# Gated state-space layer with causal convolution, window pooling and MLP

A Trainium2 kernel in Tile, and a series of changes to it. Each change is traced through the code, then its result is given.

The kernel runs 384 tokens, 256 of one prefill sequence and eight decode sequences of 16, through pooling, a gated state-space scan over eight groups and an MLP. Weights stream through `wpool`, are split into high and low fp32r parts, and are multiplied on TensorE into PSUM tiles of the tags `mm` and `ss`. In each group, `conv_in` and `taps` form the convolved inputs, and `turned` sends those of x and B through `t_scr` so that tokens lie on partitions. For a `Pair` of four heads, `eside` and `fside` form `S.E` from decays and the masked product `D.cbm`, `xside` scales `S.xT` by columns of `tok`, and `t_Y` sums `S.xdt` against `S.E` into two banks `S.Ys` in two phases. Accesses to tiles are ordered by dependency tracking, `behind` and `lump` add issue order only, and a ScalarE copy into `fence` separates the two phases of `t_Y`.

## The inputs

The reference program's inputs, by name, type and shape:

~~~text
x_prompt: float32 [1, 256, 2048]
x_sample: float32 [8, 16, 2048]
state_pool: float32 [1, 8, 15, 2048]
state_conv: float32 [1, 8, 3, 6144]
state_ssm: float32 [1, 8, 64, 64, 128]
w_in: float32 [1, 2048, 16448]
pool_w: float32 [1, 4, 512, 512]
pool_scale: float32 [1, 2048]
conv_w: float32 [1, 4, 6144]
conv_b: float32 [1, 6144]
dt_bias: float32 [1, 64]
a_log: float32 [1, 64]
d_skip: float32 [1, 64]
ssd_norm: float32 [1, 4096]
w_pool_proj: float32 [1, 2048, 2048]
w_ssd_proj: float32 [1, 4096, 2048]
w_out: float32 [1, 2048, 2048]
g_mix_pre: float32 [1, 2048]
g_mix_post: float32 [1, 2048]
w_up: float32 [1, 2048, 8192]
w_down: float32 [1, 8192, 2048]
g_mlp_pre: float32 [1, 2048]
g_mlp_post: float32 [1, 2048]
~~~

## The kernel

This version passes the check below. Parts that the changes do not touch are left out, as marked.

~~~python
from contextlib import ExitStack, contextmanager, nullcontext
import concourse.bass as bass
import concourse.tile as tile
from concourse import mybir
F32 = mybir.dt.float32
F32R = mybir.dt.float32r
I32 = mybir.dt.int32
AF = mybir.ActivationFunctionType
ALU = mybir.AluOpType
PSUM = bass.MemoryType.PSUM
DRAM = bass.MemoryType.DRAM
P = 128
T = 384
TP = 256
NB = 8
TS_ = 16
DM = 2048
KD = DM // P
G = 8
NH = 64
EPS = 1e-6
WINDOWS = (2, 4, 8, 16)
MAGIC = 1597463007.0
NWARM = 6
C_IDENT, C_ONES, C_MASK, C_CM, C_BM = 0, 128, 256, 768, 1024
C_RC, C_SCAN, C_END = 1032, 1096, 1504
V_GPRE, V_GMLP, V_PSC, V_CW, V_CB, V_NRM, V_DSK, V_DTB, V_ALOG, V_PAR, V_END = 0, 16, 32, 48, 240, 288, 320, 352, 353, 354, 384
def build(ctx, tc, io):
    nc = tc.nc
    v, s, te, gp, sy = nc.vector, nc.scalar, nc.tensor, nc.gpsimd, nc.sync
    consts = ctx.enter_context(tc.tile_pool(name="consts", bufs=1))
    wpool = ctx.enter_context(tc.tile_pool(name="wpool", bufs=3))
    psm = ctx.enter_context(tc.tile_pool(name="psm", bufs=2, space=PSUM))
    pss = ctx.enter_context(tc.tile_pool(name="pss", bufs=6, space=PSUM))
    dram = ctx.enter_context(tc.tile_pool(name="dram", bufs=1, space=DRAM))
    cst = consts.tile([P, C_END], F32, name="cst")
    onesr = consts.tile([P, P], F32R, name="onesr")
    vec = consts.tile([P, V_END], F32, name="vec")
    ident = cst[:, C_IDENT : C_IDENT + P]
    ones = cst[:, C_ONES : C_ONES + P]
    def mmtile(name):
        return psm.tile([P, 512], F32, tag="mm", name=name)
    def sstile(name):
        return pss.tile([P, 512], F32, tag="ss", name=name)
    def behind(ins):
        return nullcontext() if ins is None else tc.issue_after(ins.ins)
    cut = [None, None]
    def wfetch(src, name):
        w = wpool.tile([P, 1024], F32, tag="w", name=f"w_{name}")
        sy.dma_start(w, src)
        return w, name
    def wsplit(f):
        w, name = f
        h = wpool.tile([P, 1024], F32R, tag="wh", name=f"wh_{name}")
        l = wpool.tile([P, 1024], F32R, tag="wl", name=f"wl_{name}")
        cut[0] = s.activation(h, w, AF.Copy)
        cut[1] = v.tensor_tensor(l, w, h.bitcast(F32), ALU.subtract)
        return h, l
    def dve_later():
        return behind(cut[1])
    @contextmanager
    def later():
        with behind(cut[0]), behind(cut[1]):
            yield
    def wload(src, name):
        return wsplit(wfetch(src, name))
    def woven(a):
        return a.rearrange("p (a n) -> p n a", a=2)
    def pairs(a):
        return a.rearrange("p (n a) -> p n a", a=2)
    def even_odd(a):
        return a.rearrange("p (n a) -> p a n", a=2)
    def halves(a):
        return a.rearrange("p (a n) -> p a n", a=2)
    def mm3w(out, wh, wl, xh, xl, first, last):
        return mm3(pairs(out), wh, wl, woven(xh), woven(xl), first, last)
    def mm3(out, wh, wl, xh, xl, first, last, **how):
        te.matmul(out, wh, xh, start=first, stop=False, **how)
        te.matmul(out, wh, xl, start=False, stop=False, **how)
        return te.matmul(out, wl, xh, start=False, stop=last, **how)
    last = [None]
    bank = [mmtile]
    chain = [False]
    def half(o, q, wl_, rhs):
        h, l = wl_
        with behind(last[0] if chain[0] else None):
            for k in range(8):
                i = q * 8 + k
                c = slice(k * P, k * P + P)
                ins = mm3w(o, h[:, c], l[:, c], rhs[i][0], rhs[i][1], i == 0, i == len(rhs) - 1)
        last[0] = ins
    queue, ready = [], []
    def take(src, name):
        if not queue and not ready:
            return wload(src, name)
        while queue and len(ready) < 3:
            ready.append((queue[0][1], wload(*queue.pop(0))))
        got, hl = ready.pop(0)
        assert got == name, (got, name)
        return hl
    steps = []
    def tick():
        for todo in steps:
            todo.pop(0)()
        steps[:] = [todo for todo in steps if todo]
    def proj(units, rhs, name, hook=None):
        o = bank[0](f"pj_{name}")[:, :T]
        for q, src in enumerate(units):
            half(o, q, take(src, f"{name}_{q}"), rhs)
            if hook:
                hook()
            tick()
        return o
    def moving(o, units, lhs, tail, done, pool=None, own=0, hook=None, mid=None, held=None):
        nk = 2 * len(units)
        n = len(units)
        def mm(b, wh, wl, k, k2):
            t = slice(b * P, b * P + P)
            c = slice(k2 * 512, k2 * 512 + 512)
            mh, ml = lhs[k][0][:, t], lhs[k][1][:, t]
            out, vh, vl = pairs(o[b]), woven(wh[:, c]), woven(wl[:, c])
            te.matmul(out, mh, vh, start=k == 0 and b != held, stop=False, skip_group_check=b == held)
            te.matmul(out, mh, vl, start=False, stop=False, skip_group_check=b == held)
            last[0] = te.matmul(out, ml, vh, start=False, stop=k == nk - 1, skip_group_check=b == held)
# ... lines 125 to 133 left out
        for kp in range(n - own, n):
            f, name = wfetch(*units[kp])
            h = pool.tile([P, 1024], F32R, name=f"eh_{name}")
            l = pool.tile([P, 1024], F32R, name=f"el_{name}")
# ... lines 138 to 148 left out
    def three(name):
        return [sstile(f"{name}_{b}") for b in range(3)]
    def newton(y, a, hm):
        v.tensor_scalar(y.bitcast(I32), hm.bitcast(I32), -0.5, MAGIC - 2.0**22 - 2.0**30, ALU.mult, ALU.add)
        for _ in range(3):
            v.tensor_tensor(a, y, y, ALU.mult)
            v.tensor_tensor(a, a, hm, ALU.mult)
            v.scalar_tensor_tensor(out=y, in0=a, scalar=1.5, in1=y, op0=ALU.add, op1=ALU.mult)
        return y
    def norm_bc(pool, sumsq, n, name, after=None):
        h = pool.tile([P, T], F32R, tag="nr", name=f"nh_{name}", bufs=2)
        l = pool.tile([P, T], F32R, tag="nr", name=f"nl_{name}", bufs=2)
# ... lines 161 to 168 left out
        a = pool.tile([P, T], F32, tag="nr", name=f"na_{name}", bufs=2)
        y = pool.tile([P, T], F32, tag="nr", name=f"ny_{name}", bufs=2)
        return newton(y, a, hm)
    a_scr = [dram.tile([P, T], F32, name=f"a_scr{i}") for i in range(32)]
    ma_scr = [dram.tile([P, T], F32, name=f"ma_scr{i}") for i in range(KD)]
    gb_scr = [dram.tile([P, T], F32, name=f"gb_scr{i}") for i in range(KD)]
    t_scr = [dram.tile([T, P], F32, name=f"t_scr{i}") for i in range(40)]
    d_scr = dram.tile([P, NH], F32, name="d_scr")
    cum_scr = dram.tile([NH, T], F32, name="cum_scr")
    dec_scr = dram.tile([NH, NB], F32, name="dec_scr")
    win = io["w_in"]
    def in_units(i):
        return [win[i - 5, 0], win[i - 5, 1]]
    main = ExitStack()
    small = main.enter_context(tc.tile_pool(name="small", bufs=1, side="right"))
    xgp = main.enter_context(tc.tile_pool(name="xgp", bufs=1, side="right"))
    rstd = small.tile([P, T], F32, name="rstd")
    yx = small.tile([P, 56], F32, name="yx")[:, :3]
    xg, xr = [], []
    pha = ExitStack()
    pa = pha.enter_context(tc.tile_pool(name="pha", bufs=2, reuse_waits="tile"))
    warm = pa.tile([P, 512], mybir.dt.bfloat16, name="warm", bufs=1)
    XW = T + 512
    x0 = pa.tile([P, 928], F32, name="x0g", bufs=1)[:, : KD + XW]
# ... lines 193 to 202 left out
    def xload(k, n):
        x = pa.tile([P, n, XW], F32, name=f"xw{k}", bufs=1)
        for j in range(n):
            for c in (slice(0, cuts[1]), slice(cuts[1], XW)) if k == 1 else (slice(0, XW),):
                sy.dma_start(x[:, j, c], io["xw"][k + j][:, c])
            xr.append(x[:, j, :T])
        eu[k] = x[:, 0, T:] if n == 1 else x[:, :, T:]
    def tload(b):
        x = pa.tile([P, DM], F32, name=f"xt{b}", bufs=1)
        sy.dma_start(x, io["x_tok"][b])
        xs3.append(x)
# ... lines 214 to 225 left out
    def xsplit(k):
        x = xr[k]
        h = xgp.tile([P, T], F32R, name=f"xgh{k}")
        l = xgp.tile([P, T], F32R, name=f"xgl{k}")
# ... lines 230 to 237 left out
    def esplit(k):
        w = eu[k]
        n = 1 if k < 4 else 2
        h = wpool.tile([P, 1024], F32R, tag="wh", name=f"wh_e{k}")[:, : n * 512]
        l = wpool.tile([P, 1024], F32R, tag="wl", name=f"wl_e{k}")[:, : n * 512]
# ... lines 243 to 272 left out
    sx, hx, ax = (pa.tile([P, 3], F32, name=f"{n}x", bufs=1) for n in ("s", "h", "a"))
    def square(b, ins):
        with behind(ins):
            s.activation(xs3[b], xs3[b], AF.Square, accum_out=sx[:, b : b + 1])
# ... lines 277 to 293 left out
    dgh = pa.tile([P, 3, P], F32R, name="dgh", bufs=1)
    dgl = pa.tile([P, 3, P], F32R, name="dgl", bufs=1)
# ... lines 296 to 308 left out
    tok = small.tile([P, 11, NH], F32, name="tok")
    decb = small.tile([P, NH, NB], F32, name="decb")
    with tc.tile_pool(name="phc", bufs=1, reuse_waits="tile") as pc, tc.tile_pool(name="phc2", bufs=2, reuse_waits="tile") as pc2:
        pst = pc.tile([P, KD, NB, 15], F32, name="pst")
        gp.dma_start(pst, io["state_pool"])
        bufs = []
        for i in range(2):
            b = pc.tile([P, 640], F32, name=f"pbuf{i}")[:, :519]
            gp.memset(b[:, :15], 0.0)
            bufs.append(b)
        A = [
            (pc.tile([P, T], F32R, name=f"ah{n}"), pc.tile([P, T], F32R, name=f"al{n}")) for n in range(KD)
        ]
        dd = [[None] * 4 for _ in range(4)]
        def pool_tile(gi, k4):
# ... lines 324 to 338 left out
            stg = pc2.tile([P, 9, 15], F32, tag="stg", name=f"pstg{k}")
# ... lines 340 to 342 left out
            def rest():
                pool_rest(gi, k4, bf)
            return rest
        def pool_rest(gi, k4, bf):
# ... lines 347 to 351 left out
            while sh < w:
                nx = pc2.tile([P, 519], F32, tag="win", name=f"win{k}_{sh}")
# ... lines 354 to 356 left out
            d = pc2.tile([P, T], F32, tag="d", name=f"d{k}")
# ... lines 358 to 371 left out
            h = pc.tile([P, T], F32R, tag=f"dh{k4}", name=f"dh{k}", bufs=1)
            l = pc.tile([P, T], F32R, tag=f"dl{k4}", name=f"dl{k}", bufs=1)
# ... lines 374 to 392 left out
        def gate_a(i):
            ps = proj([io["w_ga"][i, q] for q in range(2)], xg, f"ga{i}")
            sg = pc2.tile([P, T], F32, tag="sg", name=f"sg{i}", bufs=5)
            v.tensor_tensor(halves(sg), even_odd(ps), halves(rstd), ALU.mult)
            s.activation(sg, sg, AF.Sigmoid)
            return sg
        def pool_out(i, sg):
            ps = proj([io["w_pp"][i, q] for q in range(2)], A, f"pp{i}")
            v.tensor_tensor(halves(sg), even_odd(ps), halves(sg), ALU.mult)
            gp.dma_start(ma_scr[i], sg)
        def dt_phase(pb):
            ps = mmtile("pj_dt")[:, :T]
            for q in range(2):
                w = wpool.tile([P, 1024], F32, tag="w", name=f"w_dt{q}")
                hl = wpool.tile([P, 8, 2, NH], F32R, tag="wh", name=f"wh_dt{q}")
# ... lines 408 to 415 left out
            n64 = lambda nm: pb.tile([NH, T], F32, name=nm)
# ... lines 417 to 419 left out
            nA = pb.tile([NH, 1], F32, name="nA")
# ... lines 421 to 442 left out
            tot = pb.tile([NH, 1], F32, name="tot")
            v.tensor_tensor(tot, cum[:, 127:128], cum[:, 255:256], ALU.add)
            v.tensor_scalar(nb[:, :P], cum[:, :P], cum[:, 127:128], None, ALU.subtract)
            v.tensor_scalar(we[:, :P], cum[:, :P], tot, -1.0, ALU.subtract, ALU.mult)
            v.tensor_scalar(we[:, P:TP], cum[:, P:TP], cum[:, 255:256], -1.0, ALU.subtract, ALU.mult)
            cs = cum[:, TP:].rearrange("h (b t) -> h b t", b=NB)
            last = cs[:, :, TS_ - 1 : TS_]
            v.tensor_tensor(
                we[:, TP:].rearrange("h (b t) -> h b t", b=NB), last.to_broadcast([NH, NB, TS_]), cs, ALU.subtract
            )
            s.activation(we, we, AF.Exp)
            v.tensor_tensor(dtw, dt, we, ALU.mult)
            s.activation(nb[:, TP:], cum[:, TP:], AF.Exp)
            dec = pb.tile([NH, NB], F32, name="dec")
            s.activation(dec, last.squeeze(2), AF.Exp)
            sy.dma_start(dec_scr, dec)
            sy.dma_start(decb, dec_scr.partition_broadcast(P))
            srcs = [cum[:, i * P : i * P + P] for i in range(3)] + [dt[:, i * P : i * P + P] for i in range(3)]
            srcs += [dtw[:, i * P : i * P + P] for i in range(3)] + [nb[:, :P], nb[:, TP:]]
            return srcs
        def dt_turn(srcs):
            for r in range(2):
                part = srcs[r * 8 : r * 8 + 8]
                o = sstile(f"tk{r}")
                for i, a in enumerate(part):
                    te.transpose(o[:, i * NH : i * NH + NH], a, ident[:NH, :NH])
                v.tensor_copy(
                    tok[:, r * 8 : r * 8 + len(part), :].rearrange("p a h -> p (a h)"), o[:, : len(part) * NH]
                )
                if r == 0:
                    turned_ = o.rearrange("p (a h) -> p a h", a=8)[:, 1:8:3]
                    for lo, hi in ((0, 64), (64, 0)):
                        v.tensor_copy(tok[lo : lo + 64, 1:8:3, :], turned_[hi : hi + 64])
        waiting = []
        for gi in range(4):
            for k4 in range(4):
                rest = pool_tile(gi, k4)
                if gi == 1 and k4 < 2:
                    waiting.append(rest)
                else:
                    rest()
                if gi and k4 == (gi == 1):
                    if gi == 1:
                        bank[0] = sstile
                        sg = []
                        for i in range(4):
                            sg.append(gate_a(i))
                            if waiting:
                                with later():
                                    waiting.pop(0)()
                        bank[0] = mmtile
                    pool_map(gi - 1, last[0])
        srcs = dt_phase(pc)
# ... lines 496 to 503 left out
    def gate_b(i, pool, tag, hook=None):
        ps = proj([io["w_gb"][i, q] for q in range(2)], xg, f"gb{i}", hook)
        t = pool.tile([P, T], F32, tag=tag, name=f"gbt{i}")
        with later():
            v.tensor_tensor(halves(t), even_odd(ps), halves(rstd), ALU.mult)
            s.activation(t, t, AF.Sigmoid)
        gp.dma_start(gb_scr[i], t)
    with tc.tile_pool(name="phd", bufs=2, reuse_waits="tile") as pd, tc.tile_pool(
        name="phd1", bufs=1, reuse_waits="tile"
    ) as pd1:
        cst_ = pd1.tile([P, 48, 9, 3], F32, name="cstate")
        gp.dma_start(cst_, io["state_conv"])
        cbuf = []
        for i in range(3):
            b = pd1.tile([P, 24, 19], F32, name=f"cbuf{i}")
            gp.memset(b[:, 0, :3], 0.0)
            cbuf.append(b)
        seg = lambda a: a.rearrange("p (b t) -> p b t", b=24)
        ncv = [0]
        def conv_in(ui, c, hook=None):
            ps = proj(in_units(ui), xg, f"x{c}", hook)
            b = cbuf[ncv[0] % 3]
            ncv[0] += 1
            with later():
                for a in range(2):
                    c12 = slice(a * 12, a * 12 + 12)
                    v.tensor_tensor(
                        b[:, c12, 3:],
                        even_odd(ps)[:, a].rearrange("p (b t) -> p b t", b=12),
                        seg(rstd)[:, c12],
                        ALU.mult,
                    )
            with later() if 3 < ncv[0] <= 6 else behind(silu[0]):
                s.copy(b[:, 16:, :3], cst_[:, c, 1:])
            s.copy(b[:, 1:16, :3], b[:, 0:15, 16:])
            s.copy(cst_[:, c], b[:, 15:, 16:])
            return b
        silu = [None]
        def taps(b, c, tag, nb):
            a = pd.tile([P, T], F32, tag="cacc", name=f"cacc{c}")
            w = lambda j: vec[:, V_CW + c * 4 + j : V_CW + c * 4 + j + 1]
            s.activation(seg(a), b[:, :, 0:16], AF.Copy, scale=w(0))
            for j in range(1, 4):
# ... lines 547 to 549 left out
            o = pd.tile([P, T], F32, tag=tag, name=f"xs{c}", bufs=nb)
            silu[0] = s.activation(o, a, AF.Silu, bias=vec[:, V_CB + c : V_CB + c + 1])
            return o
        def conv(ui, c, tag, nb, hook=None):
            return taps(conv_in(ui, c, hook), c, tag, nb)
        def doubled(o, src):
            for q in range(2):
                gp.dma_start(o[q::2], src.rearrange("(l t) n -> t l n", l=2))
        tokd = pd.tile([P, 2, NH], F32, name="tokd", bufs=1)
        gp.dma_start(d_scr, tok[:, 8])
        doubled(tokd, d_scr)
        def turned(src, i, o, od):
            xb, scr = [], t_scr[i]
            def turn():
                xb.append(pd.tile([P, T], F32, tag="xb", name=f"xb{i}"))
                v.transpose(xb[0], src)
            def spread():
                for q in range(4):
                    p32 = slice(q * 32, q * 32 + 32)
                    gp.dma_start(
                        scr[:, p32].rearrange("(j a) b -> a j b", a=32),
                        xb[0][p32].rearrange("p (j b) -> p j b", b=32),
                    )
            wait = [lambda: None] if i < 32 else []
            nb = o.shape[1]
            def fetch():
                gp.dma_start(o[:, 0:nb:2], scr[: nb * P].rearrange("(b t) n -> t b n", b=nb)[:, 0:nb:2])
                gp.dma_start(o[:64, 1], scr[P + 64 : TP])
                gp.dma_start(o[64:, 1], scr[P : P + 64])
                doubled(od, scr[TP:])
            steps.append(wait + [turn, spread, fetch])
        def xturned(D, g, j):
            S = D.p[j // 2]
            if j % 2 == 0:
                S.xT = pd.tile([P, 2, 3, P], F32, tag="xT", name=f"xT{S.nm}", bufs=1)
                S.xD = pd.tile([P, 2, 2, P], F32, tag="xD", name=f"xD{S.nm}", bufs=1)
            turned(D.xs[j], g * 4 + j, S.xT[:, j % 2], S.xD[:, :, j % 2])
        def lump(fn):
            with behind(last[0]):
                last[0] = fn()
        class Pair:
            pass
        def pload(S):
            S.hs = pd.tile([P, NB, 2 * P], F32, tag="hs", name=f"hs{S.nm}")
            gp.dma_start(S.hs, io["ssm"][S.qd])
        def cload(S):
            S.cbcs = []
            for q in range(2):
                cbc = pd.tile([P, 2, T], F32, tag="cbc", name=f"cbc{S.nm}_{q}")
                s.dma_start(cbc, cum_scr[S.h0 + q * 2 : S.h0 + q * 2 + 2, :].partition_broadcast(P))
                S.cbcs.append(cbc)
        def t_cb(D):
            D.cb = sstile(f"cb{D.g}")
            for sb, t0, c0, n in ((0, 0, 0, 256), (1, P, 256, P), (2, TP, T, P)):
                i = te.matmul(
                    D.cb[:, c0 : c0 + n], D.BT[:, sb * P : sb * P + P], D.CT[:, t0 : t0 + n], start=True, stop=True
                )
            return i
        def t_yi(S):
            S.yi = S.py[:, 256:]
            for c in range(4):
                for r in range(2):
                    i = te.matmul(
                        S.yi[c * 32 : c * 32 + 32, :],
                        S.D.Cm[:, r, c * 32 : c * 32 + 32],
                        S.hs[:, 2 * c + r, :],
                        start=r == 0,
                        stop=r == 1,
                    )
            return i
        def t_yT(S):
            S.Ys = []
            for q in range(2):
                Y = sstile(f"Y{S.nm}_{q}")
                i = te.transpose(Y[:, TP:T], S.yis[:, q], ident)
                S.Ys.append(Y)
            return i
        fence = small.tile([P, 1], F32, name="fence")
        sync = mybir.DependencyInfo(mybir.DependencyClass.Sync, mybir.DependencyReason.DATA)
        def t_Y(S, ph):
            if ph == 0:
                S.half = []
            else:
                f = s.copy(fence, vec[:, :1])
                for d in S.half:
                    tc.add_manual_dep(f.ins, d.ins.name, sync, reason="first halves of both banks")
            for sb, parts in enumerate(
                (
                    ((0, 0, TP, 0), (1, 64, 192, 64)),
                    ((1, TP, P, P), (0, TP + 64, 64, 192)),
                    ((0, T, 64, TP), (1, T + 64, 64, TP + 64)),
                )
            ):
                for half, e0, n, c0 in parts:
                    q = half ^ ph
                    r = slice(half * 64, half * 64 + 64)
                    for h in range(2):
                        i = te.matmul(
                            S.Ys[q][h * 64 : h * 64 + 64, c0 : c0 + n],
                            S.xdt[r, q, sb, h * 64 : h * 64 + 64],
                            S.E[r, q * 2 + h, e0 : e0 + n],
                            start=False,
                            stop=sb > 0,
                            skip_group_check=True,
                        )
                        if ph == 0:
                            S.half.append(i)
                        else:
                            tc.add_manual_dep(i.ins, f.ins.name, sync, reason="second halves of both banks")
            return i
        def t_pp(S, py):
            S.pp = py[:, :256]
            for b in range(2):
                for bl, xl in ((0, 0), (0, 1), (1, 0)):
                    i = te.matmul(
                        pairs(S.pp),
                        S.D.Bhl[:, bl, b, :],
                        S.xhl[:, xl, :, b, :].rearrange("p j n -> p n j"),
                        start=b + bl + xl == 0,
                        stop=b + bl == 2,
                        skip_group_check=True,
                    )
            return i
        def bside(D):
            D.Bhl = pd.tile([P, 2, 2, P], F32R, tag="Bhl", name=f"Bhl{D.g}", bufs=1)
            D.Bd = pd.tile([P, 2, 2, P], F32R, tag="Bd", name=f"Bd{D.g}", bufs=1)
            sign = vec[:, V_PAR + 1 : V_PAR + 2]
            with dve_later():
                s.activation(D.Bhl[:, 0], D.Bt, AF.Copy)
# ... lines 679 to 683 left out
        def cside(D):
            D.Cm = pd.tile([P, 2, P], F32, tag="Cm", name=f"Cm{D.g}", bufs=1)
            v.tensor_tensor(
                D.Cm,
                D.CT[:, TP:].unsqueeze(1).to_broadcast([P, 2, P]),
                cst[:, C_CM : C_CM + 256].rearrange("p (a t) -> p a t", a=2),
                ALU.mult,
            )
        def mside(D):
            D.cbm = pd.tile([P, 512], F32, tag="cbm", name=f"cbm{D.g}", bufs=1)
            mask = cst[:, C_MASK : C_MASK + 512]
            v.tensor_tensor(D.cbm, D.cb, mask, ALU.mult)
            for lo, hi in ((0, 64), (64, 0)):
                v.tensor_tensor(
                    D.cbm[lo : lo + 64, TP:T], D.cb[hi : hi + 64, TP:T], mask[hi : hi + 64, TP:T], ALU.mult
                )
        def yside(S):
            S.yis = pd.tile([P, 2, P], F32, tag="yis", name=f"yis{S.nm}", bufs=1)
            S.ready = v.tensor_tensor(
                S.yis.rearrange("p j (h q) -> p (j h) q", h=2),
                S.yi.rearrange("p (h q) -> p h q", h=4),
                tok[:, 10, S.h0 : S.h0 + 4].unsqueeze(2).to_broadcast([P, 4, 64]),
                ALU.mult,
            )
        def xside(S):
            S.xdt = pd.tile([P, 2, 3, P], F32, tag="xdt", name=f"xdt{S.nm}", bufs=1)
            for q in range(2):
                tv = S.xT[:, q].rearrange("p b (h q) -> p b h q", h=2)
                for o, i, nb in ((S.xdt, 3, 3), (S.xT, 6, 2)):
                    done = v.tensor_tensor(
                        o[:, q, :nb].rearrange("p b (h q) -> p b h q", h=2),
                        tv[:, :nb],
                        tok[:, i : i + nb, S.h0 + q * 2 : S.h0 + q * 2 + 2].unsqueeze(3).to_broadcast([P, nb, 2, 64]),
                        ALU.mult,
                    )
            xD = S.xD.rearrange("p l j (h q) -> p l (j h) q", h=2)
            with behind(done):
                v.tensor_tensor(
                    xD, xD, tokd[:, :, S.h0 : S.h0 + 4].unsqueeze(3).to_broadcast([P, 2, 4, 64]), ALU.mult
                )
        def hside(S):
            S.xhl = pd.tile([P, 2, 2, 2, P], F32R, tag="xhl", name=f"xhl{S.nm}", bufs=1)
            S.split = s.activation(S.xhl[:, 0], S.xT[:, :, :2], AF.Copy)
            v.tensor_tensor(S.xhl[:, 1], S.xT[:, :, :2], S.xhl[:, 0].bitcast(F32), ALU.subtract)
            S.xd = pd.tile([P, 2, 2, P], F32R, tag="xd", name=f"xd{S.nm}", bufs=1)
            with behind(S.split):
                s.activation(S.xd, S.xD, AF.Copy)
            v.scalar_tensor_tensor(
# ... lines 732 to 738 left out
        def eside(S, q):
            if q == 0:
                S.E = pd.tile([P, 4, 512], F32, tag="E", name=f"E{S.nm}", bufs=1)
# ... lines 742 to 751 left out
        def expside(S):
            s.activation(S.E, S.E, AF.Exp, scale=-1.0)
        def fside(S, h2):
            Eq = S.E[:, h2 * 2 : h2 * 2 + 2]
            with dve_later():
                v.tensor_tensor(Eq, Eq, S.D.cbm.unsqueeze(1).to_broadcast([P, 2, 512]), ALU.mult)
        def dside(S):
            hv = S.hs.rearrange("p b (h q) -> p b h q", h=4)
            dv = decb[:, S.h0 : S.h0 + 4, :].rearrange("p h b -> p b h").unsqueeze(3)
            with dve_later():
                v.tensor_tensor(hv, hv, dv.to_broadcast([P, NB, 4, 64]), ALU.mult)
        def state(S):
            def t_su():
                su = [sstile(f"su{S.nm}_{q}") for q in range(4)]
                for l in range(2):
                    for part in range(2):
                        for q in range(4):
                            t = slice(q * 32, q * 32 + 32)
                            i = te.matmul(
                                pairs(su[q][:, l * 256 : l * 256 + 256]),
                                S.D.Bd[t, part, l],
                                S.xd[t, l].rearrange("p j n -> p n j"),
                                start=part == 0,
                                stop=part == 1,
                            )
                for q in range(4):
                    hr = S.hs[:, q::4].rearrange("p h (a n) -> p h a n", a=2)
                    v.tensor_tensor(hr, hr, su[q].rearrange("p (h n a) -> p h a n", h=2, a=2), ALU.add)
                return i
            lump(t_su)
            gp.dma_start(io["new_ssm_s"][S.qd], S.hs)
        def final(S):
            D, g = S.D, S.g
            pe = pd.tile([P, 2, P], F32, tag="pe", name=f"pe{S.nm}", bufs=1)
            s.copy(pe, even_odd(S.pp))
            s.dma_start(io["new_ssm_p"][S.qd], pe.rearrange("p j n -> p (j n)"))
            if S.jp == 0:
                D.ssum = pd.tile([P, T], F32, tag="ssum", name=f"ssum{g}", bufs=1)
            for q, j in enumerate(S.js):
                x, z = D.xs[j], D.zs[j]
                v.scalar_tensor_tensor(
                    out=x,
                    in0=x,
                    scalar=vec[:, V_DSK + g * 4 + j : V_DSK + g * 4 + j + 1],
                    in1=S.Ys[q][:, :T],
                    op0=ALU.mult,
                    op1=ALU.add,
                )
                v.tensor_tensor(z, z, x, ALU.mult)
                if j == 0:
                    s.activation(D.ssum, z, AF.Square)
                else:
                    qs = pd.tile([P, T], F32, tag="ysq", name=f"ysq{g}_{j}")
                    s.activation(qs, z, AF.Square)
                    gp.tensor_tensor(D.ssum, D.ssum, qs, ALU.add)
# ... lines 807 to 815 left out
        def pair(D, jp):
            S = Pair()
            S.D, S.g, S.jp, S.js = D, D.g, jp, (jp * 2, jp * 2 + 1)
            S.nm, S.qd = f"{D.g}_{jp}", D.g * 2 + jp
            S.h0 = S.qd * 4
            return S
        chain[0] = True
        for g in range(G):
            cs = [g * 4, 32 + g, g * 4 + 1, 40 + g, g * 4 + 2, g * 4 + 3]
            names = [f"x{c}" for c in cs] + [f"z{g}_{j}" for j in range(4)]
            queue.extend((in_units(17 + g * 10 + i)[q], f"{nm}_{q}") for i, nm in enumerate(names) for q in range(2))
        queue.extend((io["w_gb"][i, q], f"gb{i}_{q}") for i in range(KD) for q in range(2))
        queue.extend((io["w_ssd"][i, q], f"sp{i}_{q}") for i in range(KD) for q in range(4))
        queue.extend((io["w_out"][nb, kp], f"wo{nb}_{kp}") for nb in range(4) for kp in range(8 if nb < 3 else 3))
        prev = None
        for g in range(G + 1):
            if g == G:
                S = prev.p[1]
# ... lines 834 to 843 left out
                def between():
                    with later():
                        for fn in work.pop(0):
                            fn()
                for i in range(4):
                    gate_b(i, pd, "cacc", between)
                py = mmtile("pp_last")
                lump(lambda: t_pp(prev.p[1], py))
                lump(lambda: t_yT(prev.p[1]))
                lump(lambda: t_Y(prev.p[1], 0))
                state(prev.p[1])
                lump(lambda: t_Y(prev.p[1], 1))
                final(prev.p[1])
                for i in range(4, 8):
                    gate_b(i, pd, "cacc")
                finish(prev)
                break
            u0 = 17 + g * 10
            D = Pair()
# ... lines 863 to 865 left out
            b0 = conv_in(u0, g * 4)
            def first():
                D.xs.append(taps(b0, g * 4, "xs", 6))
            seen = []
            def first_behind():
                seen.append(1)
                if len(seen) == 2:
                    with later():
                        first()
                    xturned(D, g, 0)
            if g:
                first()
                xside(prev.p[1])
                hside(prev.p[1])
                xturned(D, g, 0)
                eside(prev.p[1], 0)
            D.BT = conv(u0 + 1, 32 + g, "BT", 2, None if g else first_behind)
            D.Bt = pd.tile([P, 2, P], F32, tag="Bt", name=f"Bt{g}", bufs=1)
            D.BD = pd.tile([P, 2, P], F32, tag="BD", name=f"BD{g}", bufs=1)
            turned(D.BT, 32 + g, D.Bt, D.BD)
            if g:
                eside(prev.p[1], 1)
                expside(prev.p[1])
            cload(D.p[0])
            D.xs.append(conv(u0 + 2, g * 4 + 1, "xs", 6))
            xturned(D, g, 1)
            pload(D.p[0])
            if g:
                dside(prev.p[1])
                fside(prev.p[1], 0)
            D.CT = conv(u0 + 3, 40 + g, "CT", 2)
            D.done = silu[0]
            if g:
                fside(prev.p[1], 1)
            cside(D)
            b2 = conv_in(u0 + 4, g * 4 + 2)
            S = D.p[0]
            S.py = mmtile(f"py{S.nm}")
            if g:
                lump(lambda: t_pp(prev.p[1], S.py))
            lump(lambda: t_cb(D))
            if g:
                lump(lambda: t_yT(prev.p[1]))
                lump(lambda: t_Y(prev.p[1], 0))
            lump(lambda: t_yi(S))
            if g:
                lump(lambda: t_Y(prev.p[1], 1))
            mside(D)
            yside(S)
            if g:
                state(prev.p[1])
                final(prev.p[1])
            D.xs.append(taps(b2, g * 4 + 2, "xs", 6))
            with nullcontext() if g else behind(S.ready):
                xside(S)
                hside(S)
            xturned(D, g, 2)
            D.xs.append(conv(u0 + 5, g * 4 + 3, "xs", 6))
            xturned(D, g, 3)
            with nullcontext() if g else behind(D.done):
                eside(S, 0)
            def zproj(j):
                ps = proj(in_units(u0 + 6 + j), xg, f"z{g}_{j}")
                z = pd.tile([P, T], F32, tag="zs", name=f"zs{g}_{j}", bufs=8)
                with later():
                    v.tensor_tensor(halves(z), even_odd(ps), halves(rstd), ALU.mult)
                    s.activation(z, z, AF.Silu)
                D.zs.append(z)
            zproj(0)
            with nullcontext() if g else behind(S.split):
                eside(S, 1)
                expside(S)
            cload(D.p[1])
            with nullcontext() if g else behind(S.split):
                bside(D)
            dside(S)
# ... lines 942 to 946 left out
            if g:
                finish(prev)
            zproj(3)
            S1 = D.p[1]
            S1.py = mmtile(f"py{S1.nm}")
            lump(lambda: t_pp(S, S1.py))
            lump(lambda: t_yT(S))
            lump(lambda: t_Y(S, 0))
            lump(lambda: t_yi(S1))
            lump(lambda: t_Y(S, 1))
            yside(S1)
            state(S)
            final(S)
            prev = D
        gp.dma_start(io["new_conv"], cst_)
    ms_ = []
    mpool = ExitStack()
    with ExitStack() as phe:
        pe1 = phe.enter_context(tc.tile_pool(name="phe", bufs=1, reuse_waits="tile"))
        pe2 = phe.enter_context(tc.tile_pool(name="phe2", bufs=4, reuse_waits="tile"))
        pe4 = phe.enter_context(tc.tile_pool(name="phe4", bufs=2, reuse_waits="tile"))
        ab = []
        def aload():
            for i in (len(ab), len(ab) + 1):
                a = pe2.tile([P, T], F32, tag="ar", name=f"ar{i}")
                sy.dma_start(a, a_scr[i])
                h = pe1.tile([P, T], F32R, name=f"abh{i}")
                l = pe1.tile([P, T], F32R, name=f"abl{i}")
                with later():
                    s.activation(h, a, AF.Copy)
                    v.tensor_tensor(l, a, h.bitcast(F32), ALU.subtract)
                ab.append((h, l))
        for i in range(8, KD):
            gate_b(i, pe4, "gbt", aload)
        chain[0] = False
        main.close()
        mp = mpool.enter_context(tc.tile_pool(name="mp", bufs=1, side="right", reuse_waits="tile"))
        for i in range(KD):
            ma, gb = (mp.tile([P, T], F32, tag=f"{n}r", name=f"{n}r{i}", bufs=2) for n in ("ma", "gb"))
# ... lines 986 to 988 left out
            h = mp.tile([P, T], F32R, name=f"mh{i}")
            l = mp.tile([P, T], F32R, name=f"ml{i}")
# ... lines 991 to 995 left out
    res = ctx.enter_context(tc.tile_pool(name="res", bufs=1, reuse_waits="tile"))
    x1 = res.tile([P, 3, DM], F32, name="x1")
    r2 = res.tile([P, T], F32, name="r2")
    root = [None, None]
    def postnorm(pool, st, b, name, doubled=False):
        pre, ms, rt, y = (pool.tile([P, 1], F32, tag=f"n{i}", name=f"n{i}_{name}{b}", bufs=3) for i in range(4))
# ... lines 1002 to 1017 left out
    NE = 4
    pg0 = ctx.enter_context(tc.tile_pool(name="pg0", bufs=1, reuse_waits="tile"))
    xs2 = []
    def xtiles(pool, n):
        for _ in range(n):
            k = len(xs2)
            xs2.append((pool.tile([P, T], F32R, name=f"x1h{k}"), pool.tile([P, T], F32R, name=f"x1l{k}")))
    xtiles(pg0, NE)
    with tc.tile_pool(name="phf", bufs=1, side="right", reuse_waits="tile") as pf, tc.tile_pool(
        name="phf2", bufs=2, side="right", reuse_waits="tile"
    ) as pf2:
        hm = pf.tile([P, 3, DM], F32, name="hm")
        st = pf.tile([P, 3, 4], F32, name="st1")
        st2 = pf.tile([P, 3, 4], F32, name="st2")
        phk = ExitStack()
        pk = phk.enter_context(tc.tile_pool(name="phk", bufs=1, reuse_waits="tile"))
        ys = [None] * 3
        ca, cd = [None], [None]
        def act(fn):
            with behind(ca[0]):
                ca[0] = fn()
        def dve(fn):
            with behind(cd[0]):
                cd[0] = fn()
        def residual(b, i):
            xb = x1[:, b, blk(i)]
            dve(
                lambda: v.scalar_tensor_tensor(
                    out=xb, in0=hm[:, b, blk(i)], scalar=ys[b], in1=xb, op0=ALU.mult, op1=ALU.add
                )
            )
        def square(b, i):
            q = pf2.tile([P, 512], F32, tag="q", name=f"q2_{b}_{i}", bufs=1)
            act(lambda: s.activation(q, x1[:, b, blk(i)], AF.Square, accum_out=st2[:, b, i : i + 1]))
        A, L = [], []
        def turn(o, blocks, ks):
            with behind(last[0]):
                j = 0
                for k in ks:
                    for b in blocks:
                        i = te.transpose(o[:, j * P : j * P + P], x1[:, b, k * P : k * P + P], ident)
                        j += 1
            last[0] = i
        def early_turn():
            j = len(A)
            A.append(sstile(f"trm{j}"))
            turn(A[j], (0, 1), (2 * j, 2 * j + 1))
        def late_turn():
            i = len(L)
            L.append(sstile(f"trl{i}"))
            turn(L[i], (2,), range(4 * i, 4 * i + 4))
        def part(k, late):
# ... lines 1070 to 1075 left out
            return halves(o[:, i * n : i * n + n]), h, l, g1
        def hi(ks, late):
            for k in ks:
                src, h, l, g1 = part(k, late)
                act(lambda: s.activation(h, src, AF.Copy, scale=g1))
        def lo(ks, late):
            for k in ks:
                src, h, l, g1 = part(k, late)
# ... lines 1084 to 1088 left out
        def first_turns():
            early_turn()
            early_turn()
            hi(range(4), False)
            lo(range(4), False)
        for nb in range(4):
            gpo = pf2.tile([P, 512], F32, tag="gpo", name=f"gpo{nb}", bufs=1)
# ... lines 1096 to 1098 left out
            def scaled(b, nb, o, gpo):
                return v.tensor_tensor(hm[:, b, blk(nb)], o[b], gpo, ALU.mult)
            def done(b):
                q = pf2.tile([P, 512], F32, tag="q", name=f"q1_{nb}_{b}", bufs=1)
# ... lines 1103 to 1132 left out
        pga = ctx.enter_context(tc.tile_pool(name="pga", bufs=1, reuse_waits="tile"))
# ... lines 1134 to 1138 left out
        def weft(a, t):
            return halves(a)[:, :, t].rearrange("p a n -> p n a")
        def prod(ns, ks, t=slice(0, 192)):
            with behind(last[0]):
                for k in ks:
# ... lines 1144 to 1174 left out
        def chained(src, name):
            w, _ = wfetch(src, name)
            h = wpool.tile([P, 1024], F32R, tag="wh", name=f"wh_{name}")
            l = wpool.tile([P, 1024], F32R, tag="wl", name=f"wl_{name}")
            act(lambda: s.activation(h, w, AF.Copy))
            dve(lambda: v.tensor_tensor(l, w, h.bitcast(F32), ALU.subtract))
            return h, l
# ... lines 1182 to 1225 left out
        dgh = pf.tile([P, 3, P], F32R, name="dgh2")
        dgl = pf.tile([P, 3, P], F32R, name="dgl2")
# ... lines 1228 to 1244 left out
    with tc.tile_pool(name="phg", bufs=1, reuse_waits="tile") as pg, tc.tile_pool(
        name="phg2", bufs=2, reuse_waits="tile"
    ) as pg2:
        hacc = pg.tile([P, 3, DM], F32, name="hacc")
        gpo = pg.tile([P, DM], F32, name="gpo2")
        gp.dma_start(gpo, io["g_mlp_post"].partition_broadcast(P))
        s.activation(gpo, gpo, AF.Copy, scale=-0.5)
        st3 = pg.tile([P, 3, 4], F32, name="st3")
        pg.tile([P, 112], F32, name="pad_e")
        NC = 8
        for c8 in range(NC):
            hh = []
            for f8 in range(8):
                f = c8 * 8 + f8
                ps = ups[f] if f < 3 else proj([io["w_up"][f, 0], io["w_up"][f, 1]], xs2, f"up{f}")
                t = pg2.tile([P, T], F32, tag="t", name=f"ht{f}")
# ... lines 1261 to 1265 left out
                h = pg2.tile([P, T], F32R, tag=f"hh{f8}", name=f"hh{f}", bufs=1)
                l = pg2.tile([P, T], F32R, tag=f"hl{f8}", name=f"hl{f}", bufs=1)
# ... lines 1268 to 1270 left out
            for nb in range(4):
# ... lines 1272 to 1276 left out
                def done(b):
# ... lines 1278 to 1287 left out
                    q = pg2.tile([P, 512], F32, tag="q3", name=f"q3_{nb}_{b}")
# ... lines 1289 to 1292 left out
                    if b == 0:
                        pg.tile([P, 128], F32, name="pad_z")
                    z3 = pg.tile([P, 512], F32, name=f"z3_{b}")
# ... lines 1296 to 1337 left out
def _tiles(np, w, cols):
    kt = w.shape[0] // P
    return np.stack([w[:, c : c + P].reshape(kt // 8, 8, P, P).transpose(0, 2, 1, 3).reshape(kt // 8, P, 1024) for c in cols])
def _moving(np, w):
    r, c = w.shape
    return np.ascontiguousarray(
        w.reshape(r // 256, 2, P, c // 512, 256, 2).transpose(3, 0, 2, 1, 5, 4)
    ).reshape(c // 512, r // 256, P, 1024)
def kernel(**inputs):
# ... lines 1347 to 1408 left out
    io = {k: nc.dram_tensor(k, x.shape, F32, kind="ExternalInput").ap() for k, x in d.items()}
    for k, shp in outs.items():
        io[k] = nc.dram_tensor(k, shp, F32, kind="ExternalOutput").ap()
# ... lines 1412 to 1430 left out
~~~

## The check

Each version is built for the chip and then run in the instruction-level simulator with its race detector on. The run must end, and the outputs must be finite and agree with the reference within bounds. A version can fail by a data race (a PSUM bank conflict among them), a semaphore race, a deadlock, NaN or inf, wrong values, a read of memory that it has not written, or a refusal by the build. The simulator fills memory that was never written with NaN and refuses most reads of bytes that still belong to an earlier tile. Tile gives a tile its slot at its first write; tiles of one tag take their slots in the order in which the code first writes them, while other ready work may be reordered; a deadlock over slots is found when the kernel is built.

## Change 1, to the kernel above

~~~diff
--- before.py
+++ after.py
@@ -469,10 +469,6 @@
                 v.tensor_copy(
                     tok[:, r * 8 : r * 8 + len(part), :].rearrange("p a h -> p (a h)"), o[:, : len(part) * NH]
                 )
-                if r == 0:
-                    turned_ = o.rearrange("p (a h) -> p a h", a=8)[:, 1:8:3]
-                    for lo, hi in ((0, 64), (64, 0)):
-                        v.tensor_copy(tok[lo : lo + 64, 1:8:3, :], turned_[hi : hi + 64])
         waiting = []
         for gi in range(4):
             for k4 in range(4):
~~~

The change removes from `dt_turn` the two copies that rewrite slots 1, 4 and 7 of `tok` with their 64-row halves exchanged, leaving the plain copy of those slots. Two things are to be checked: whether the rows of `tok` that `xside` multiplies follow the same token order as block 1 of `S.xT`, and whether the rows of `S.E` for block 1 follow the order of `D.cbm`.

In `fetch`, `gp.dma_start(o[:64, 1], scr[P + 64 : TP])` puts tokens 192 to 255 in rows 0 to 63 of block 1, and the next line puts tokens 128 to 191 in rows 64 to 127. `dt_turn` now fills `tok` by the plain copy alone, so row 0 of slots 4 (`dt`) and 7 (`dtw`) is token 128. `xside` multiplies the two row by row. Token 192's x is scaled by token 128's `dt` in `S.xdt` and by token 128's `dtw` in `S.xT`. The orders differ by 64 tokens.

`mside` still writes `D.cbm[lo : lo + 64, TP:T]` from rows `hi`, so row 0 of columns 256:384 is token 192. `cbc` is a `partition_broadcast`, equal in every row, so a row of `S.E` takes its own `cum` from slot 1 of `tok`, now token 128 in row 0. `fside` multiplies mismatched rows.

`t_Y` and `t_pp` then sum wrongly weighted terms for tokens 128 to 255. The prefill output and prefill state come out wrong, while decode slots 2, 5 and 8 are untouched.

Verdict: it gives wrong values.

Result: the version gave wrong values.

~~~text
output 0 (1, 256, 2048): relative error 3.484e-01 (under 2e-2 is asked for); farthest at (0, 217, 1014): 1.3410367965698242 for -4.0555524826049805
output 1 (8, 16, 2048): relative error 1.826e-06 (under 2e-2 is asked for); farthest at (4, 11, 830): -1.0772955417633057 for -1.0772783756256104
output 2 (1, 1, 15, 2048): relative error 8.891e-07 (under 2e-2 is asked for); farthest at (0, 0, 2, 1617): -3.381192684173584 for -3.3811838626861572
output 3 (1, 1, 3, 6144): relative error 8.368e-07 (under 2e-2 is asked for); farthest at (0, 0, 1, 3645): -2.3138396739959717 for -2.313847303390503
output 4 (1, 1, 64, 64, 128): relative error 1.336e+00 (under 2e-2 is asked for); farthest at (0, 0, 20, 3, 81): -0.09775404632091522 for 2.8271238803863525
[cut]
~~~

## Change 2, to the kernel above

~~~diff
--- before.py
+++ after.py
@@ -469,10 +469,6 @@
                 v.tensor_copy(
                     tok[:, r * 8 : r * 8 + len(part), :].rearrange("p a h -> p (a h)"), o[:, : len(part) * NH]
                 )
-                if r == 0:
-                    turned_ = o.rearrange("p (a h) -> p a h", a=8)[:, 1:8:3]
-                    for lo, hi in ((0, 64), (64, 0)):
-                        v.tensor_copy(tok[lo : lo + 64, 1:8:3, :], turned_[hi : hi + 64])
         waiting = []
         for gi in range(4):
             for k4 in range(4):
@@ -533,7 +529,7 @@
                         seg(rstd)[:, c12],
                         ALU.mult,
                     )
-            with later() if 3 < ncv[0] <= 6 else behind(silu[0]):
+            with later() if 3 < ncv[0] <= 6 else nullcontext():
                 s.copy(b[:, 16:, :3], cst_[:, c, 1:])
             s.copy(b[:, 1:16, :3], b[:, 0:15, 16:])
             s.copy(cst_[:, c], b[:, 15:, 16:])
@@ -573,9 +569,7 @@
             wait = [lambda: None] if i < 32 else []
             nb = o.shape[1]
             def fetch():
-                gp.dma_start(o[:, 0:nb:2], scr[: nb * P].rearrange("(b t) n -> t b n", b=nb)[:, 0:nb:2])
-                gp.dma_start(o[:64, 1], scr[P + 64 : TP])
-                gp.dma_start(o[64:, 1], scr[P : P + 64])
+                gp.dma_start(o, scr[: nb * P].rearrange("(b t) n -> t b n", b=nb))
                 doubled(od, scr[TP:])
             steps.append(wait + [turn, spread, fetch])
         def xturned(D, g, j):
@@ -624,38 +618,18 @@
                 i = te.transpose(Y[:, TP:T], S.yis[:, q], ident)
                 S.Ys.append(Y)
             return i
-        fence = small.tile([P, 1], F32, name="fence")
-        sync = mybir.DependencyInfo(mybir.DependencyClass.Sync, mybir.DependencyReason.DATA)
-        def t_Y(S, ph):
-            if ph == 0:
-                S.half = []
-            else:
-                f = s.copy(fence, vec[:, :1])
-                for d in S.half:
-                    tc.add_manual_dep(f.ins, d.ins.name, sync, reason="first halves of both banks")
-            for sb, parts in enumerate(
-                (
-                    ((0, 0, TP, 0), (1, 64, 192, 64)),
-                    ((1, TP, P, P), (0, TP + 64, 64, 192)),
-                    ((0, T, 64, TP), (1, T + 64, 64, TP + 64)),
-                )
-            ):
-                for half, e0, n, c0 in parts:
-                    q = half ^ ph
-                    r = slice(half * 64, half * 64 + 64)
-                    for h in range(2):
+        def t_Y(S):
+            for q, Y in enumerate(S.Ys):
+                for sb, e0, c0, n in ((0, 0, 0, TP), (1, TP, P, P), (2, T, TP, P)):
+                    for c in range(4):
                         i = te.matmul(
-                            S.Ys[q][h * 64 : h * 64 + 64, c0 : c0 + n],
-                            S.xdt[r, q, sb, h * 64 : h * 64 + 64],
-                            S.E[r, q * 2 + h, e0 : e0 + n],
+                            Y[c * 32 : c * 32 + 32, c0 : c0 + n],
+                            S.xdt[:, q, sb, c * 32 : c * 32 + 32],
+                            S.E[:, q * 2 + c // 2, e0 : e0 + n],
                             start=False,
                             stop=sb > 0,
                             skip_group_check=True,
                         )
-                        if ph == 0:
-                            S.half.append(i)
-                        else:
-                            tc.add_manual_dep(i.ins, f.ins.name, sync, reason="second halves of both banks")
             return i
         def t_pp(S, py):
             S.pp = py[:, :256]
@@ -691,12 +665,7 @@
             )
         def mside(D):
             D.cbm = pd.tile([P, 512], F32, tag="cbm", name=f"cbm{D.g}", bufs=1)
-            mask = cst[:, C_MASK : C_MASK + 512]
-            v.tensor_tensor(D.cbm, D.cb, mask, ALU.mult)
-            for lo, hi in ((0, 64), (64, 0)):
-                v.tensor_tensor(
-                    D.cbm[lo : lo + 64, TP:T], D.cb[hi : hi + 64, TP:T], mask[hi : hi + 64, TP:T], ALU.mult
-                )
+            v.tensor_tensor(D.cbm, D.cb, cst[:, C_MASK : C_MASK + 512], ALU.mult)
         def yside(S):
             S.yis = pd.tile([P, 2, P], F32, tag="yis", name=f"yis{S.nm}", bufs=1)
             S.ready = v.tensor_tensor(
@@ -850,9 +819,8 @@
                 py = mmtile("pp_last")
                 lump(lambda: t_pp(prev.p[1], py))
                 lump(lambda: t_yT(prev.p[1]))
-                lump(lambda: t_Y(prev.p[1], 0))
+                lump(lambda: t_Y(prev.p[1]))
                 state(prev.p[1])
-                lump(lambda: t_Y(prev.p[1], 1))
                 final(prev.p[1])
                 for i in range(4, 8):
                     gate_b(i, pd, "cacc")
@@ -906,10 +874,8 @@
             lump(lambda: t_cb(D))
             if g:
                 lump(lambda: t_yT(prev.p[1]))
-                lump(lambda: t_Y(prev.p[1], 0))
+                lump(lambda: t_Y(prev.p[1]))
             lump(lambda: t_yi(S))
-            if g:
-                lump(lambda: t_Y(prev.p[1], 1))
             mside(D)
             yside(S)
             if g:
@@ -951,9 +917,8 @@
             S1.py = mmtile(f"py{S1.nm}")
             lump(lambda: t_pp(S, S1.py))
             lump(lambda: t_yT(S))
-            lump(lambda: t_Y(S, 0))
+            lump(lambda: t_Y(S))
             lump(lambda: t_yi(S1))
-            lump(lambda: t_Y(S, 1))
             yside(S1)
             state(S)
             final(S)
~~~

The change loads, masks and scales block 1 in plain row order, makes `t_Y` a single pass of 128-row matmuls without `fence`, and drops `behind(silu[0])` from the state copy. Two things are to be checked: whether `tok`, `S.xT`, `D.Bt`, `D.cbm` and `S.E` share one token order in block 1, and whether each `start=False` matmul in `t_Y` meets the written-bits its sum needs.

`fetch` now reads `scr[: nb * P]` as `t b n`, so row 0 of block 1 is token 128 in both `S.xT` and `D.Bt`. `dt_turn` leaves slots 1, 4 and 7 in plain order. `t_cb` puts token 128 in row 0 of columns 256:384, and `mside` keeps each row. `cbc` is a `partition_broadcast`, equal in every row, so a row of `S.E` takes its own `cum` from slot 1, which is plain too. All five agree.

`te.transpose(Y[:, TP:T], S.yis[:, q], ident)` opens each bank and leaves bits set in columns 256:384 only. The Trainium skill (PSUM — Partial Sum Buffer) says that a matmul without `first_mm` overwrites where the bit is clear and adds where it is set. Block 0 overwrites 0:256, block 1 adds into 128:256, and block 2 adds into 256:384. Each `c` has its own 32-partition quadrant.

The single pass also takes in the entries of `S.E` that the phases skipped, whose sources lie after their targets or in another decode sequence; a causal mask holds zero there. Every operand of `t_Y` spans all 128 rows, so no two row tiles meet in a bank. `behind(silu[0])` gave issue order only; access tracking still orders the copy into `b`.

Verdict: it passes the check.

Result: the version passed the check.

## Change 3, on top of change 2

~~~diff
--- before.py
+++ after.py
@@ -569,7 +569,9 @@
             wait = [lambda: None] if i < 32 else []
             nb = o.shape[1]
             def fetch():
-                gp.dma_start(o, scr[: nb * P].rearrange("(b t) n -> t b n", b=nb))
+                gp.dma_start(o[:, 0:nb:2], scr[: nb * P].rearrange("(b t) n -> t b n", b=nb)[:, 0:nb:2])
+                gp.dma_start(o[:64, 1], scr[P + 64 : TP])
+                gp.dma_start(o[64:, 1], scr[P : P + 64])
                 doubled(od, scr[TP:])
             steps.append(wait + [turn, spread, fetch])
         def xturned(D, g, j):
~~~

The change makes `fetch` load block 1 of `o` in two DMAs that exchange its 64-row halves, in place of one plain DMA. Two things are to be checked: whether block 1 of `S.xT` has the token order of the `tok` slots that `xside` multiplies into it, and whether block 1 of `S.xdt` has the row order of `S.E` in the matmuls of `t_Y`.

`gp.dma_start(o[:64, 1], scr[P + 64 : TP])` puts tokens 192 to 255 in rows 0 to 63 of block 1, and the next line puts tokens 128 to 191 below them. In the version it starts from, `dt_turn` fills `tok` by one plain copy, so row 0 of slots 4 and 7 is token 128. `xside` multiplies blocks 0 to 2 by slots 3 to 5 and blocks 0 and 1 by slots 6 and 7, row by row. Token 192's x is therefore scaled by the `dt` and the `dtw` of token 128.

`t_Y` contracts all 128 rows of `S.xdt[:, q, sb, c * 32 : c * 32 + 32]` against columns 256:384 of `S.E`. `fside` multiplied those columns by `D.cbm`, whose row 0 there is token 128, because `mside` has no exchange. Row 0 of `S.xdt` is token 192, so its x meets another token's weight.

In `t_pp`, `D.Bt` and `S.xT` share the exchanged order, but the `dtw` factor belongs to another token. The prefill output and prefill state are both wrong.

Verdict: it gives wrong values.

Result: the version gave wrong values.

~~~text
output 0 (1, 256, 2048): relative error 2.121e-01 (under 2e-2 is asked for); farthest at (0, 206, 51): -1.1860712766647339 for 1.7029396295547485
output 1 (8, 16, 2048): relative error 1.826e-06 (under 2e-2 is asked for); farthest at (4, 11, 830): -1.0772955417633057 for -1.0772783756256104
output 2 (1, 1, 15, 2048): relative error 8.891e-07 (under 2e-2 is asked for); farthest at (0, 0, 2, 1617): -3.381192684173584 for -3.3811838626861572
output 3 (1, 1, 3, 6144): relative error 8.368e-07 (under 2e-2 is asked for); farthest at (0, 0, 1, 3645): -2.3138396739959717 for -2.313847303390503
output 4 (1, 1, 64, 64, 128): relative error 1.336e+00 (under 2e-2 is asked for); farthest at (0, 0, 20, 3, 81): -0.09775404632091522 for 2.8271238803863525
[cut]
~~~

## Change 4, on top of change 2

~~~diff
--- before.py
+++ after.py
@@ -469,6 +469,10 @@
                 v.tensor_copy(
                     tok[:, r * 8 : r * 8 + len(part), :].rearrange("p a h -> p (a h)"), o[:, : len(part) * NH]
                 )
+                if r == 0:
+                    turned_ = o.rearrange("p (a h) -> p a h", a=8)[:, 1:8:3]
+                    for lo, hi in ((0, 64), (64, 0)):
+                        v.tensor_copy(tok[lo : lo + 64, 1:8:3, :], turned_[hi : hi + 64])
         waiting = []
         for gi in range(4):
             for k4 in range(4):
~~~

The change adds to `dt_turn` two copies that rewrite slots 1, 4 and 7 of `tok` with their 64-row halves exchanged. Two things are to be checked: whether the exchanged slots have the token order of block 1 of `S.xT` where `xside` multiplies them, and whether the block 1 columns of `S.E` have the row order of `D.cbm` where `fside` multiplies them.

`turned_` takes `[:, 1:8:3]` of the transposed bank, which is slots 1, 4 and 7, and the loop over `((0, 64), (64, 0))` copies rows 64 to 127 into rows 0 to 63 and back. Row 0 of slots 4 and 7 becomes token 192. In the version it starts from, `fetch` loads `o` with one DMA in plain order, so row 0 of block 1 of `S.xT` is token 128. `xside` multiplies row by row: token 128's x takes token 192's `dt` in `S.xdt` and its `dtw` in `S.xT`. The orders differ.

`mside` there is one multiply of `D.cb` by the mask, and `t_cb` puts token 128 in row 0 of columns 256:384. `cbc` is a `partition_broadcast`, the same in every row, so the row's own `cum` in `S.E` is slot 1, now token 192 in row 0. `fside` multiplies that by token 128's row of `D.cbm`.

Both faults lie in block 1, which holds tokens 128 to 255. `t_Y` and `t_pp` carry them into the prefill output and the prefill state, which come out wrong.

Verdict: it gives wrong values.

Result: the version gave wrong values.

~~~text
output 0 (1, 256, 2048): relative error 3.484e-01 (under 2e-2 is asked for); farthest at (0, 217, 1014): 1.3410375118255615 for -4.0555524826049805
output 1 (8, 16, 2048): relative error 1.826e-06 (under 2e-2 is asked for); farthest at (4, 11, 830): -1.0772955417633057 for -1.0772783756256104
output 2 (1, 1, 15, 2048): relative error 8.891e-07 (under 2e-2 is asked for); farthest at (0, 0, 2, 1617): -3.381192684173584 for -3.3811838626861572
output 3 (1, 1, 3, 6144): relative error 8.368e-07 (under 2e-2 is asked for); farthest at (0, 0, 1, 3645): -2.3138396739959717 for -2.313847303390503
output 4 (1, 1, 64, 64, 128): relative error 1.336e+00 (under 2e-2 is asked for); farthest at (0, 0, 20, 3, 81): -0.09775404632091522 for 2.8271238803863525
[cut]
~~~

## Change 5, to the kernel above

~~~diff
--- before.py
+++ after.py
@@ -573,9 +573,7 @@
             wait = [lambda: None] if i < 32 else []
             nb = o.shape[1]
             def fetch():
-                gp.dma_start(o[:, 0:nb:2], scr[: nb * P].rearrange("(b t) n -> t b n", b=nb)[:, 0:nb:2])
-                gp.dma_start(o[:64, 1], scr[P + 64 : TP])
-                gp.dma_start(o[64:, 1], scr[P : P + 64])
+                gp.dma_start(o, scr[: nb * P].rearrange("(b t) n -> t b n", b=nb))
                 doubled(od, scr[TP:])
             steps.append(wait + [turn, spread, fetch])
         def xturned(D, g, j):
~~~

The change makes `fetch` load all blocks of `o` with one DMA in plain row order, in place of three that exchange the 64-row halves of block 1. Two things are to be checked: whether block 1 of `S.xT` has the token order of the `tok` slots used in `xside`, and whether the row halves of `S.xdt` that `t_Y` takes for block 1 match those of `S.E`.

`gp.dma_start(o, scr[: nb * P].rearrange("(b t) n -> t b n", b=nb))` puts token 128 in row 0 of block 1 and token 192 in row 64. `dt_turn` still rewrites slots 1, 4 and 7 of `tok` with exchanged halves, so row 0 of slots 4 and 7 is token 192. `xside` multiplies the block by these slots row by row. Token 128's x gets token 192's `dt` in `S.xdt` and its `dtw` in `S.xT`, from which `t_pp` forms the prefill state. The orders disagree.

In `t_Y`, `(1, TP, P, P)` takes rows 64 to 127 with columns 256:384 of `S.E`. `fside` has multiplied those columns by `D.cbm`, where `mside` put tokens 128 to 191 in these rows. `S.xdt` now has tokens 192 to 255 there, so these reach targets 128 to 191, which lie before them. `(0, TP + 64, 64, 192)` takes rows 0 to 63, now tokens 128 to 191, into targets 192 to 255 only.

The row halves do not match, and the prefill output and state are wrong.

Verdict: it gives wrong values.

Result: the version gave wrong values.

~~~text
output 0 (1, 256, 2048): relative error 2.121e-01 (under 2e-2 is asked for); farthest at (0, 206, 51): -1.1860710382461548 for 1.7029396295547485
output 1 (8, 16, 2048): relative error 1.826e-06 (under 2e-2 is asked for); farthest at (4, 11, 830): -1.0772955417633057 for -1.0772783756256104
output 2 (1, 1, 15, 2048): relative error 8.891e-07 (under 2e-2 is asked for); farthest at (0, 0, 2, 1617): -3.381192684173584 for -3.3811838626861572
output 3 (1, 1, 3, 6144): relative error 8.368e-07 (under 2e-2 is asked for); farthest at (0, 0, 1, 3645): -2.3138396739959717 for -2.313847303390503
output 4 (1, 1, 64, 64, 128): relative error 1.336e+00 (under 2e-2 is asked for); farthest at (0, 0, 20, 3, 81): -0.09775404632091522 for 2.8271238803863525
[cut]
~~~

## Change 6, to the kernel above

~~~diff
--- before.py
+++ after.py
@@ -533,7 +533,7 @@
                         seg(rstd)[:, c12],
                         ALU.mult,
                     )
-            with later() if 3 < ncv[0] <= 6 else behind(silu[0]):
+            with later() if 3 < ncv[0] <= 6 else nullcontext():
                 s.copy(b[:, 16:, :3], cst_[:, c, 1:])
             s.copy(b[:, 1:16, :3], b[:, 0:15, 16:])
             s.copy(cst_[:, c], b[:, 15:, 16:])
~~~

The change replaces `behind(silu[0])` with `nullcontext()` around the state copy in `conv_in`, outside the fourth to sixth calls. Two things are to be checked: whether the copy into `b[:, 16:, :3]` stays ordered after the `taps` reads of that `cbuf` tile's earlier use, and whether `cst_[:, c, 1:]` is read before the later copy overwrites `cst_[:, c]`.

`conv_in` takes `cbuf[ncv[0] % 3]`, so a tile returns after three calls. A group makes six calls. The `taps` of the first are traced before the second group member's conv or, in group 0, inside its hook, and those of the fifth, `b2`, before the sixth. So the reads of `b`, such as `s.activation(seg(a), b[:, :, 0:16], AF.Copy, scale=w(0))`, are traced before the next writer of that tile. Access tracking then orders the copy into `b[:, 16:, :3]` after them. `behind(silu[0])` added an issue edge to an activation that reads `a`, not `b`; the order of `b` did not rest on it.

Each of the 48 calls has its own `c`, in the order that `cs` lists. In one call, `s.copy(b[:, 16:, :3], cst_[:, c, 1:])` reads the old state and `s.copy(cst_[:, c], b[:, 15:, 16:])` overwrites it later. Both run on ScalarE and access `cst_`, so the write is tracked after the read. The source columns 16 to 18 do not overlap columns 0 to 2.

Dropping an issue edge adds no wait, so no circle can form.

Verdict: it passes the check.

Result: the version passed the check.

## Change 7, to the kernel above

~~~diff
--- before.py
+++ after.py
@@ -652,10 +652,6 @@
                             stop=sb > 0,
                             skip_group_check=True,
                         )
-                        if ph == 0:
-                            S.half.append(i)
-                        else:
-                            tc.add_manual_dep(i.ins, f.ins.name, sync, reason="second halves of both banks")
             return i
         def t_pp(S, py):
             S.pp = py[:, :256]
~~~

The change stops `t_Y` from recording its first-phase matmuls in `S.half` and from making its second-phase matmuls depend on the `fence` copy. Two things are to be checked: whether second-phase matmuls into a bank of `S.Ys` start only after the other row half's first-phase matmuls there finish, and whether the instructions between the phases at each call site keep those row tiles apart.

`S.half = []` is set in phase 0 and no line appends to it, so in phase 1 `for d in S.half:` runs zero times. The copy `f` waits for no matmul, and no matmul waits for `f`. With `q = half ^ ph`, phase 0 ends in `S.Ys[1]` with rows 64 to 127 on columns 320:384. Phase 1 begins in the same bank with rows 0 to 63 on columns 0:256, both with `h` of 0 in partitions 0 to 63. Only issue order lies between them.

At `g` of 0 the phases stand around `lump(lambda: t_yi(S1))`. That is eight matmuls into `S1.py`, reading `Cm` and `S1.hs`, with no wait for a completion in `S.Ys`. The other sites have `t_yi(S)` and `state(prev.p[1])`; `lump` adds issue order only.

The Trainium skill (TensorE: Matmul & The Clock Gate) states that matmuls on different row tiles run concurrently, starting about 4 ns apart. To the race detector issue order is thus no protection, and for it the two row tiles race on one bank quadrant of `S.Ys[1]`.

Verdict: it fails with a data race.

Result: the version failed with a data race.

~~~text
PsumBankConflict: PSUM bank conflict (core 0): PE WRITE(Y0_0_1_4999) and the earlier PE WRITE(Y0_0_1_4999) both use PSUM bank 2, partitions 0-31, and nothing orders them: the earlier instruction is PE instruction #3063 and engine PE is only synchronized with PE instructions through #2996. PSUM collision: two Tensor Engine matmuls from different row tiles (stationary operands at SBUF partitions 64 and 0, tiling mode 64x64) write the same PSUM bank quadrant (partitions 0-63 and 0-63) without ordering. The PE array runs different row tiles of one tiling mode concurrently; on trn2 this is NRT error 1004 (PSUM_COLLISION) at 4 or more fp32 columns per matmul and silently wrong sums at 1-2 columns. Order the two with a semaphore wait, or put them on different banks. (neuron-cc's scheduler fences such pairs, in a pass concourse does not run; Tile serializes the accesses to each PSUM bank.)
[cut]
~~~

## Change 8, on top of change 6

~~~diff
--- before.py
+++ after.py
@@ -469,10 +469,6 @@
                 v.tensor_copy(
                     tok[:, r * 8 : r * 8 + len(part), :].rearrange("p a h -> p (a h)"), o[:, : len(part) * NH]
                 )
-                if r == 0:
-                    turned_ = o.rearrange("p (a h) -> p a h", a=8)[:, 1:8:3]
-                    for lo, hi in ((0, 64), (64, 0)):
-                        v.tensor_copy(tok[lo : lo + 64, 1:8:3, :], turned_[hi : hi + 64])
         waiting = []
         for gi in range(4):
             for k4 in range(4):
@@ -624,15 +620,13 @@
                 i = te.transpose(Y[:, TP:T], S.yis[:, q], ident)
                 S.Ys.append(Y)
             return i
-        fence = small.tile([P, 1], F32, name="fence")
-        sync = mybir.DependencyInfo(mybir.DependencyClass.Sync, mybir.DependencyReason.DATA)
+        def fence(i, done):
+            info = mybir.DependencyInfo(mybir.DependencyClass.Sync, mybir.DependencyReason.DATA)
+            for d in done:
+                tc.add_manual_dep(i.ins, d.ins.name, info, reason="row tiles of a bank")
         def t_Y(S, ph):
             if ph == 0:
                 S.half = []
-            else:
-                f = s.copy(fence, vec[:, :1])
-                for d in S.half:
-                    tc.add_manual_dep(f.ins, d.ins.name, sync, reason="first halves of both banks")
             for sb, parts in enumerate(
                 (
                     ((0, 0, TP, 0), (1, 64, 192, 64)),
@@ -655,7 +649,7 @@
                         if ph == 0:
                             S.half.append(i)
                         else:
-                            tc.add_manual_dep(i.ins, f.ins.name, sync, reason="second halves of both banks")
+                            fence(i, S.half)
             return i
         def t_pp(S, py):
             S.pp = py[:, :256]
@@ -691,12 +685,7 @@
             )
         def mside(D):
             D.cbm = pd.tile([P, 512], F32, tag="cbm", name=f"cbm{D.g}", bufs=1)
-            mask = cst[:, C_MASK : C_MASK + 512]
-            v.tensor_tensor(D.cbm, D.cb, mask, ALU.mult)
-            for lo, hi in ((0, 64), (64, 0)):
-                v.tensor_tensor(
-                    D.cbm[lo : lo + 64, TP:T], D.cb[hi : hi + 64, TP:T], mask[hi : hi + 64, TP:T], ALU.mult
-                )
+            v.tensor_tensor(D.cbm, D.cb, cst[:, C_MASK : C_MASK + 512], ALU.mult)
         def yside(S):
             S.yis = pd.tile([P, 2, P], F32, tag="yis", name=f"yis{S.nm}", bufs=1)
             S.ready = v.tensor_tensor(
~~~

The change removes the half-exchanging steps for `tok` and `D.cbm`, and makes second-phase matmuls of `t_Y` depend directly on those in `S.half` instead of through a ScalarE copy. Two things are to be checked: whether `tok`, `D.cbm` and block 1 of `S.xT` share one token order, and whether a Sync dependency between two TensorE instructions makes the later wait for the earlier's completion.

`fetch` still puts tokens 192 to 255 in rows 0 to 63 of block 1 of `S.xT`. `tok` now has the plain copy alone, and `mside` one plain multiply, so row 0 is token 128 in both. `xside` scales token 192's x by token 128's `dt`. The orders differ, and the prefill values would be wrong.

`fence(i, S.half)` ties each phase 1 matmul to the twelve of phase 0, and all of them are on TensorE. Between two TensorE matmuls Tile gives queue order only, so the edge leaves issue order and no semaphore wait. In the version it starts from, the edge went to ScalarE and back. Phase 0 ends in `S.Ys[1]` with rows 64 to 127 on columns 320:384. Phase 1 opens there with rows 0 to 63 on columns 0:256, in the same partitions 0 to 63.

The race detector takes row tiles of one mode as concurrent, so to it this is a data race. It is met first: the race is in group 0's first pair, while outputs are compared after the run.

Verdict: it fails with a data race.

Result: the version failed with a data race.

~~~text
PsumBankConflict: PSUM bank conflict (core 0): PE WRITE(Y0_0_1_4994) and the earlier PE WRITE(Y0_0_1_4994) both use PSUM bank 2, partitions 0-31, and nothing orders them: the earlier instruction is PE instruction #3063 and engine PE is only synchronized with PE instructions through #2996. PSUM collision: two Tensor Engine matmuls from different row tiles (stationary operands at SBUF partitions 64 and 0, tiling mode 64x64) write the same PSUM bank quadrant (partitions 0-63 and 0-63) without ordering. The PE array runs different row tiles of one tiling mode concurrently; on trn2 this is NRT error 1004 (PSUM_COLLISION) at 4 or more fp32 columns per matmul and silently wrong sums at 1-2 columns. Order the two with a semaphore wait, or put them on different banks. (neuron-cc's scheduler fences such pairs, in a pass concourse does not run; Tile serializes the accesses to each PSUM bank.)
[cut]
~~~
